# Re-phasing of the hand-placed SBUF layout: shifted weight slots, the large scratch region, and the two borrowed high-part weight buffers

A Trainium2 kernel in raw Bass, reviewed for correctness before it was run.

## The reference

~~~python
import jax, jax.numpy as jnp
from jax import lax
import numpy as np
D_MODEL = 1024
BATCH = 1
SEQ = 512
DEPTH = 2
CHUNK = 64
N_EVEN = (DEPTH + 1) // 2
N_ODD = DEPTH // 2
LRU_WIDTH = 512
LRU_BLOCKS = 8
LRU_BLOCK = LRU_WIDTH // LRU_BLOCKS
LRU_CONV = 4
LRU_C = 8.0
SB_HEADS = 8
SB_HEAD_DIM = 64
SB_WIDTH = SB_HEADS * SB_HEAD_DIM
SB_QBLOCK = 128
EVEN_IN = 2 * LRU_WIDTH + 3 * SB_WIDTH
EVEN_MIX = LRU_WIDTH + SB_WIDTH
SW_HEADS = 16
SW_KV_HEADS = 4
SW_GROUPS = SW_HEADS // SW_KV_HEADS
SW_HEAD_DIM = 64
SW_WINDOW = 128
SW_WINDOW_CHUNKS = SW_WINDOW // CHUNK
ODD_IN = (SW_HEADS + 2 * SW_KV_HEADS) * SW_HEAD_DIM
ROPE_THETA = 10000.0
D_FF = 2816
FFN_CONV = 3
RMS_EPS = 1e-6
kernel_name = "hybrid_rglru_stickbreak_swa_convffn"
def rms_norm(x, g):
    xf = x.astype(jnp.float32)
    y = xf * lax.rsqrt(jnp.mean(xf * xf, axis=-1, keepdims=True) + RMS_EPS) * g.astype(jnp.float32)
    return y.astype(x.dtype)
def causal_dwconv(x, w, b):
    K = w.shape[0]
    S = x.shape[1]
    xp = jnp.pad(x, ((0, 0), (K - 1, 0), (0, 0)))
    y = xp[:, 0:S] * w[0]
    for k in range(1, K):
        y = y + xp[:, k:k + S] * w[k]
    return y + b
def rope(x, pos):
    half = x.shape[-1] // 2
    inv = ROPE_THETA ** (-jnp.arange(half, dtype=jnp.float32) / half)
    ang = pos.astype(jnp.float32)[..., None] * inv
    cos = jnp.cos(ang)[:, :, None, :]
    sin = jnp.sin(ang)[:, :, None, :]
    xf = x.astype(jnp.float32)
    x1, x2 = xf[..., :half], xf[..., half:]
    return jnp.concatenate([x1 * cos - x2 * sin, x2 * cos + x1 * sin], axis=-1).astype(x.dtype)
def rglru(x, w_a, b_a, w_x, b_x, lam):
    B, S, W = x.shape
    xf = x.astype(jnp.float32)
    xb = xf.reshape(B, S, LRU_BLOCKS, LRU_BLOCK)
    r = jax.nn.sigmoid(jnp.einsum('bsnc,ncd->bsnd', xb, w_a.astype(jnp.float32)) + b_a).reshape(B, S, W)
    i = jax.nn.sigmoid(jnp.einsum('bsnc,ncd->bsnd', xb, w_x.astype(jnp.float32)) + b_x).reshape(B, S, W)
    log_a = -LRU_C * r * jax.nn.softplus(-lam.astype(jnp.float32))
    a = jnp.exp(log_a)
    u = jnp.sqrt(-jnp.expm1(2.0 * log_a)) * (i * xf)
    def combine(left, right):
        a1, b1 = left
        a2, b2 = right
        return a1 * a2, a2 * b1 + b2
    _, h = lax.associative_scan(combine, (a, u), axis=1)
    return h.astype(x.dtype)
def stick_breaking(q, k, v):
    B, S, _ = q.shape
    q = q.reshape(B, S, SB_HEADS, SB_HEAD_DIM).transpose(0, 2, 1, 3)
    k = k.reshape(B, S, SB_HEADS, SB_HEAD_DIM).transpose(0, 2, 1, 3)
    v = v.reshape(B, S, SB_HEADS, SB_HEAD_DIM).transpose(0, 2, 1, 3)
    nqb = S // SB_QBLOCK
    qb = q.reshape(B, SB_HEADS, nqb, SB_QBLOCK, SB_HEAD_DIM).transpose(2, 0, 1, 3, 4)
    starts = jnp.arange(nqb, dtype=jnp.int32) * SB_QBLOCK
    key_pos = jnp.arange(S, dtype=jnp.int32)
    scale = SB_HEAD_DIM ** -0.5
    def one_block(args):
        q_blk, start = args
        z = jnp.einsum('bhqd,bhsd->bhqs', q_blk, k).astype(jnp.float32) * scale
        t = start + jnp.arange(SB_QBLOCK, dtype=jnp.int32)
        mask = key_pos[None, :] < t[:, None]
        sp = jnp.where(mask, jax.nn.softplus(z), 0.0)
        log_w = jax.nn.log_sigmoid(z) - (lax.cumsum(sp, axis=3, reverse=True) - sp)
        w = jnp.where(mask, jnp.exp(log_w), 0.0)
        return jnp.einsum('bhqs,bhsd->bhqd', w.astype(v.dtype), v)
    o = lax.map(one_block, (qb, starts))
    return o.transpose(1, 0, 3, 2, 4).reshape(B, S, SB_WIDTH)
def even_mixer(h, w_in, conv_w, conv_b, w_a, b_a, w_x, b_x, lam, w_out):
    u = h @ w_in
    o1 = LRU_WIDTH
    o2 = o1 + LRU_WIDTH
    o3 = o2 + SB_WIDTH
    o4 = o3 + SB_WIDTH
    xr, gr, q, k, v = u[..., :o1], u[..., o1:o2], u[..., o2:o3], u[..., o3:o4], u[..., o4:]
    xr = causal_dwconv(xr, conv_w, conv_b)
    y_a = rglru(xr, w_a, b_a, w_x, b_x, lam) * jax.nn.gelu(gr, approximate=True)
    y_b = stick_breaking(q, k, v)
    return jnp.concatenate([y_a, y_b], axis=-1) @ w_out
def odd_mixer(h, positions, w_qkv, sinks, w_o):
    B, S, _ = h.shape
    nc = S // CHUNK
    u = h @ w_qkv
    nq = SW_HEADS * SW_HEAD_DIM
    nk = SW_KV_HEADS * SW_HEAD_DIM
    q = rope(u[..., :nq].reshape(B, S, SW_HEADS, SW_HEAD_DIM), positions)
    k = rope(u[..., nq:nq + nk].reshape(B, S, SW_KV_HEADS, SW_HEAD_DIM), positions)
    v = u[..., nq + nk:].reshape(B, S, SW_KV_HEADS, SW_HEAD_DIM)
    q = q.reshape(B, nc, CHUNK, SW_KV_HEADS, SW_GROUPS, SW_HEAD_DIM)
    k = k.reshape(B, nc, CHUNK, SW_KV_HEADS, SW_HEAD_DIM)
    v = v.reshape(B, nc, CHUNK, SW_KV_HEADS, SW_HEAD_DIM)
    pad = SW_WINDOW_CHUNKS - 1
    kp = jnp.pad(k, ((0, 0), (pad, 0), (0, 0), (0, 0), (0, 0)))
    vp = jnp.pad(v, ((0, 0), (pad, 0), (0, 0), (0, 0), (0, 0)))
    k_band = jnp.concatenate([kp[:, i:i + nc] for i in range(SW_WINDOW_CHUNKS)], axis=2)
    v_band = jnp.concatenate([vp[:, i:i + nc] for i in range(SW_WINDOW_CHUNKS)], axis=2)
    scores = jnp.einsum('bcqkgd,bcskd->bckgqs', q, k_band).astype(jnp.float32) * (SW_HEAD_DIM ** -0.5)
    band_chunk = jnp.arange(nc)[:, None] - pad + jnp.arange(SW_WINDOW_CHUNKS)[None, :]
    valid = jnp.repeat(band_chunk >= 0, CHUNK, axis=1)
    scores = jnp.where(valid[None, :, None, None, None, :], scores, jnp.finfo(jnp.float32).min)
    sink = sinks.astype(jnp.float32).reshape(SW_KV_HEADS, SW_GROUPS)[None, None, :, :, None, None]
    sink = jnp.broadcast_to(sink, scores.shape[:-1] + (1,))
    p = jax.nn.softmax(jnp.concatenate([scores, sink], axis=-1), axis=-1)[..., :-1]
    o = jnp.einsum('bckgqs,bcskd->bcqkgd', p.astype(v.dtype), v_band)
    return o.reshape(B, S, nq) @ w_o
def conv_ffn(h, w_up, conv_w, conv_b, w_down):
    u = causal_dwconv(h @ w_up, conv_w, conv_b)
    g, val = u[..., :D_FF], u[..., D_FF:]
    return (jax.nn.gelu(g, approximate=True) * val) @ w_down
def setup_inputs(seed: int = 0) -> dict:
    key = jax.random.key(seed)
    ks = jax.random.split(key, 24)
    f32 = jnp.float32
    def nrm(k, shape, fan_in):
        return jax.random.normal(k, shape, f32) * (fan_in ** -0.5)
    def small(k, shape, s=0.01):
        return jax.random.normal(k, shape, f32) * s
    x = jax.random.normal(ks[0], (BATCH, SEQ, D_MODEL), f32)
    positions = jnp.broadcast_to(jnp.arange(SEQ, dtype=jnp.int32)[None, :], (BATCH, SEQ))
    even_w_in = nrm(ks[1], (N_EVEN, D_MODEL, EVEN_IN), D_MODEL)
    even_conv_w = nrm(ks[2], (N_EVEN, LRU_CONV, LRU_WIDTH), LRU_CONV)
    even_conv_b = small(ks[3], (N_EVEN, LRU_WIDTH))
    lru_w_a = nrm(ks[4], (N_EVEN, LRU_BLOCKS, LRU_BLOCK, LRU_BLOCK), LRU_BLOCK)
    lru_b_a = small(ks[5], (N_EVEN, LRU_BLOCKS, LRU_BLOCK))
    lru_w_x = nrm(ks[6], (N_EVEN, LRU_BLOCKS, LRU_BLOCK, LRU_BLOCK), LRU_BLOCK)
    lru_b_x = small(ks[7], (N_EVEN, LRU_BLOCKS, LRU_BLOCK))
    a_c = jax.random.uniform(ks[8], (N_EVEN, LRU_WIDTH), f32, minval=0.9, maxval=0.999)
    a0 = a_c ** (1.0 / LRU_C)
    lru_lambda = jnp.log(a0) - jnp.log1p(-a0)
    even_w_out = nrm(ks[9], (N_EVEN, EVEN_MIX, D_MODEL), EVEN_MIX)
    odd_w_qkv = nrm(ks[10], (N_ODD, D_MODEL, ODD_IN), D_MODEL)
    odd_sinks = small(ks[11], (N_ODD, SW_HEADS), 0.5)
    odd_w_o = nrm(ks[12], (N_ODD, SW_HEADS * SW_HEAD_DIM, D_MODEL), SW_HEADS * SW_HEAD_DIM)
    ffn_w_up = nrm(ks[13], (DEPTH, D_MODEL, 2 * D_FF), D_MODEL)
    ffn_conv_w = nrm(ks[14], (DEPTH, FFN_CONV, 2 * D_FF), FFN_CONV)
    ffn_conv_b = small(ks[15], (DEPTH, 2 * D_FF))
    ffn_w_down = nrm(ks[16], (DEPTH, D_FF, D_MODEL), D_FF)
    norm_mix_pre = 1.0 + small(ks[17], (DEPTH, D_MODEL), 0.05)
    norm_mix_post = 1.0 + small(ks[18], (DEPTH, D_MODEL), 0.05)
    norm_ffn_pre = 1.0 + small(ks[19], (DEPTH, D_MODEL), 0.05)
    norm_ffn_post = 1.0 + small(ks[20], (DEPTH, D_MODEL), 0.05)
    return {"x": x, "positions": positions,
            "even_w_in": even_w_in, "even_conv_w": even_conv_w, "even_conv_b": even_conv_b,
            "lru_w_a": lru_w_a, "lru_b_a": lru_b_a, "lru_w_x": lru_w_x, "lru_b_x": lru_b_x,
            "lru_lambda": lru_lambda, "even_w_out": even_w_out,
            "odd_w_qkv": odd_w_qkv, "odd_sinks": odd_sinks, "odd_w_o": odd_w_o,
            "ffn_w_up": ffn_w_up, "ffn_conv_w": ffn_conv_w, "ffn_conv_b": ffn_conv_b, "ffn_w_down": ffn_w_down,
            "norm_mix_pre": norm_mix_pre, "norm_mix_post": norm_mix_post,
            "norm_ffn_pre": norm_ffn_pre, "norm_ffn_post": norm_ffn_post}
def reference(x, positions, even_w_in, even_conv_w, even_conv_b, lru_w_a, lru_b_a, lru_w_x, lru_b_x,
              lru_lambda, even_w_out, odd_w_qkv, odd_sinks, odd_w_o, ffn_w_up, ffn_conv_w, ffn_conv_b,
              ffn_w_down, norm_mix_pre, norm_mix_post, norm_ffn_pre, norm_ffn_post):
    for layer in range(DEPTH):
        j = layer // 2
        h = rms_norm(x, norm_mix_pre[layer])
        if layer % 2 == 0:
            m = even_mixer(h, even_w_in[j], even_conv_w[j], even_conv_b[j], lru_w_a[j], lru_b_a[j],
                           lru_w_x[j], lru_b_x[j], lru_lambda[j], even_w_out[j])
        else:
            m = odd_mixer(h, positions, odd_w_qkv[j], odd_sinks[j], odd_w_o[j])
        x = x + rms_norm(m, norm_mix_post[layer])
        h = rms_norm(x, norm_ffn_pre[layer])
        f = conv_ffn(h, ffn_w_up[layer], ffn_conv_w[layer], ffn_conv_b[layer], ffn_w_down[layer])
        x = x + rms_norm(f, norm_ffn_post[layer])
    return x
_drawn_inputs = setup_inputs
def setup_inputs(seed=0):
    import zlib
    import numpy as np
    out = dict(_drawn_inputs(seed))
    spreads = {}
    factors = {'lru_b_a': 38.337, 'lru_b_x': 28.481, 'odd_sinks': 8.0, 'ffn_conv_b': 3.924}
    for name, (base, spread) in spreads.items():
        noise = np.random.default_rng([zlib.crc32(name.encode()), seed]).standard_normal(out[name].shape)
        drawn = base * np.exp(spread * noise) if base else spread * noise
        out[name] = __import__('jax').numpy.asarray(drawn.astype(out[name].dtype))
    for name, factor in factors.items():
        out[name] = (out[name] * factor).astype(out[name].dtype)
    return out
~~~

## The kernel before

This version passed the check below.

Parts that the change does not touch are left out, as marked.

~~~python
from contextlib import ExitStack
import numpy as np
import concourse.bass as bass
from concourse import mybir
F32 = mybir.dt.float32
F32R = mybir.dt.float32r
BF16 = mybir.dt.bfloat16
I32 = mybir.dt.int32
ALU = mybir.AluOpType
ACT = mybir.ActivationFunctionType
AX = mybir.AxisListType
P = 128
T = 512
D = 1024
DT = D // P
TT = T // P
LRU = 512
LT = LRU // P
HD = 64
SB_HEADS = 8
PAIRS = SB_HEADS // 2
F = 2816
FT = F // P
CHUNK = 64
NCH = T // CHUNK
KV = 4
EPS = 1e-6
SCALE = HD ** -0.5
RING = 3
UK = 8
DOWN_K = [(0, 8), (8, 16), (16, FT)]
WIDE_K = [(0, 4), (4, 8), (8, 12), (12, 16), (16, 20), (20, FT)]
WIDE_TAIL = 4
N_IN, N_OUT, N_UP, N_DOWN, N_QKV = 10, 4, FT, 4 * len(DOWN_K), 6
U_IN = 0
U_OUT = [N_IN, 0]
U_UP = [U_OUT[0] + N_OUT, 0]
U_DOWN = [U_UP[0] + N_UP, 0]
U_QKV = U_DOWN[0] + N_DOWN
U_OUT[1] = U_QKV + N_QKV
U_UP[1] = U_OUT[1] + N_OUT
U_DOWN[1] = U_UP[1] + N_UP
N_UNITS = U_DOWN[1] + N_DOWN
G_SHIFT = N_DOWN - 4
HALF = T // 2
N_BOUNDARY = 3
V_CONV = 64
V_CONVB, V_BA, V_BX, V_LAM = V_CONV + 16, V_CONV + 20, V_CONV + 24, V_CONV + 28
V_ROWS0 = V_LAM + 4
V_ROWSF = 4 * 2 * FT
def group_of(u):
    shift = 0
    for layer in range(2):
        if u >= U_DOWN[layer] + N_DOWN:
            shift += G_SHIFT
        elif u >= U_DOWN[layer]:
            return U_DOWN[layer] - shift + (u - U_DOWN[layer]) // len(DOWN_K)
    return u - shift
G_QKV = group_of(U_QKV)
G_OUT1 = group_of(U_OUT[1])
U_V = U_QKV + 2
ROPE_UNITS = [U_QKV + j for j in (0, 1, 3, 4, 5)]
U_LAST_OUT = U_OUT[1] + 3
U_OUT_END = U_OUT[0] + N_OUT - 1
OWN_SLOT = U_UP + [U_LAST_OUT, U_OUT_END]
SW_STEPS = 2 * KV
SHIFTED = {2, 7, U_UP[0] + 1, U_QKV, U_QKV + 1, U_QKV + 2, U_UP[1] + 1, *(U_DOWN[0] + 9 + c for c in range(3))}
SHIFT = 320
SLOT_PAD = 512
HALVED = {U_UP[0], U_UP[0] + 1, U_QKV, U_QKV + 1, U_UP[1], U_UP[1] + 1}
def post_squares(bi):
    return 8 * bi
def post_sums(bi):
    return (0, 12, 12 + 8)[bi]
def last_square(bi, h):
    return 6 + h if bi == 1 else 4 + 3 * h
def pre_sums(p):
    return (DT - 1) * p
def a_halves(bi):
    return (0, 3, 4)[bi]
def full_tiles(bi):
    return (0, 1, 4)[bi]
def evacuated(g):
    return g + 1 - N_IN if g < G_QKV else g + 1 - N_IN - N_QKV
def slot(u):
    if u in OWN_SLOT:
        return RING + OWN_SLOT.index(u)
    return (u - sum(u > x for x in OWN_SLOT)) % RING
def buffer(u):
    return RING + len(OWN_SLOT) + slot(u) if u in SHIFTED else slot(u)
def slot_before(u):
    return max((v for v in range(u) if slot(v) == slot(u)), default=-1)
def loaded_at(u):
    return 16 * sum(slot(v) == slot(u) for v in range(2, u + 1))
def build(nc, io, out):
    es = ExitStack()
    def sem(name):
        return es.enter_context(nc.semaphore(name))
    base = (nc.sbuf_base + 31) // 32 * 32
    where = [base]
    def at(name, shape, dt, offset):
        return nc.alloc_sbuf_tensor_at(name, shape, dt, offset=offset)
    def size(shape, dt):
        n = 2 if dt == BF16 else 4
        for s in shape[1:]:
            n *= s
        return (n + 31) // 32 * 32
    def begin_at(r):
        where[0] += (r - where[0]) % 512
    def place(name, shape, dt):
        t = at(name, shape, dt, where[0])
        where[0] += size(shape, dt)
        return t
    w_raw, w_lo, w_hi = [], [], []
    for s in range(RING):
        w_lo.append(at(f"w_lo{s}", [P, UK, 2, P], F32R, where[0]))
        w_raw.append(place(f"w_raw{s}", [P, UK, 2, P], F32))
        w_hi.append(place(f"w_hi{s}", [P, UK, 2, P], F32R))
        where[0] += SLOT_PAD
    x_at = where[0]
    x = place("x", [P, DT, T], F32)
    m_at = where[0]
    m = at("m", [P, DT, T], F32, m_at)
    hx_hi = place("hx_hi", [P, DT, T], F32R)
    hx_lo_f32 = at("hx_lo_f32", [P, DT, T], F32, where[0])
    hx_lo = place("hx_lo", [P, DT, T], F32R)
    const = place("const", [P, 2 * P + 2], F32)
    ident, ones = (const[:, P * i:P * i + P] for i in range(2))
    inv_freq, rope_sign = const[:, 2 * P:2 * P + 1], const[:, 2 * P + 1:2 * P + 2]
    nearest = place("nearest", [P, T], F32)
    vec = place("vec", [P, V_ROWS0 + 2 * V_ROWSF], F32)
    nlam = place("nlam", [P, LT], F32)
    plam = place("plam", [P, LT], F32)
    narrow = place("narrow", [P, 10, 8], F32)
    std = place("std", [P, TT], F32)
    rcol = place("rcol", [P, TT], F32)
    sink = place("sink", [P, 8], F32)
    nsink = place("nsink", [P, 8], F32)
    sink_row = place("sink_row", [P, 16], F32)
    rbc = place("rbc", [P, T], F32)
    tables_at = where[0]
    cos_t = place("cos_t", [P, T], F32)
    sin_t = place("sin_t", [P, T], F32)
    sumsq_at = where[0]
    sumsq = place("sumsq", [P, T], F32)
    tmp0 = where[0]
    ug = place("ug", [P, T], F32)
    uv = place("uv", [P, T], F32)
    cg = place("cg", [P, T], F32)
    cv = place("cv", [P, T], F32)
    begin_at(128)
    g0 = where[0]
    big0 = g0 + 320
    g_hi = place("g_hi", [P, FT, T], F32R)
    g_lo = place("g_lo", [P, FT, T], F32R)
    where[0] += big0 - g0
    assert where[0] <= nc.sbuf_usable_end, (where[0], nc.sbuf_usable_end)
    sq = [at(f"sq{b}", [P, T], F32, tmp0 + (0, 2, 3)[b] * T * 4) for b in range(3)]
    class big:
        at_ = big0
    def inbig(name, shape, dt):
        t = at(name, shape, dt, big.at_)
        big.at_ += size(shape, dt)
        assert big.at_ <= where[0], name
        return t
    SPAN = sum(T - P * j for j in range(TT))
    ROWS_AT = {3: 0, 2: T, 0: 2 * T - P, 1: 2 * T}
    KEYS_AT = {j: ROWS_AT[TT - 1 - j] for j in range(TT)}
    yb_hi = inbig("yb_hi", [P, LT, T], F32R)
    yb_lo = inbig("yb_lo", [P, LT, T], F32R)
    v0 = inbig("v0", [P, TT, LRU], F32)
    q_at = big.at_
    qT = inbig("qT", [P, LT, T], F32)
    K_AT = [big.at_, sumsq_at, tmp0 + 2 * T * 4, tmp0 + 3 * T * 4]
    kT = [inbig("kT0", [P, T], F32), sumsq] + [at(f"kT{2 + i}", [P, T], F32, tmp0 + (2 + i) * T * 4) for i in range(2)]
    sig = [inbig(f"sig{e}", [P, 2 * SPAN], F32) for e in range(2)]
    keep, taken = ([t[:, SPAN * i:SPAN * i + SPAN] for t in sig] for i in range(2))
    w_keys = keep
    warm = at("warm", [P, HALF], F32, big0)
    lru0 = big.at_
    xc = inbig("xc", [P, LT, T], F32)
    ya_hi = at("ya_hi", [P, LT, T], F32R, big.at_)
    lru_a = at("lru_a", [P, LT, T], F32, big.at_)
    lru_r = inbig("lru_r", [P, LT, T], F32)
    ya_lo = at("ya_lo", [P, LT, T], F32R, big.at_)
    lru_i = inbig("lru_i", [P, LT, T], F32)
    gr = at("gr", [P, LT, T], F32, big.at_)
    xc_sw = at("xc_sw", [P, LT, T], F32, big.at_)
    lru_th = inbig("lru_th", [P, LT, T], F32)
    pos_i = at("pos_i", [P, T], I32, big.at_)
    assert big.at_ + T * 4 <= nc.sbuf_usable_end
    gate_w = at("gate_w", [P, 2, LT, P], F32, tables_at)
    ang, turns, angc = (at(n, [P, T], F32, big0 + (24 + i) * T * 4) for i, n in enumerate(("ang", "turns", "angc")))
    for layer in range(2):
        own_at = big0 + (1 + layer) * DT * T * 4
        w_lo.append(at(f"w_lo_x{layer}", [P, UK, 2, P], F32R, own_at))
        w_raw.append(at(f"w_raw_x{layer}", [P, UK, 2, P], F32, own_at))
        w_hi.append(at(f"w_hi_x{layer}", [P, UK, 2, P], F32R, own_at + DT * T * 4))
    shifted = []
    for s in range(RING):
        a = base + s * (2 * UK * 2 * P * 4 + SLOT_PAD) + SHIFT
        shifted.append((at(f"w_lo_s{s}", [P, UK, 2, P], F32R, a), at(f"w_raw_s{s}", [P, UK, 2, P], F32, a),
                        at(f"w_hi_s{s}", [P, UK, 2, P], F32R, a + UK * 2 * P * 4)))
    for slots, t in ((w_lo, hx_lo), (w_raw, hx_lo_f32)):
        for u in (U_LAST_OUT, U_OUT_END):
            assert OWN_SLOT.index(u) == len(slots) - RING
            slots.append(t[:, :, HALF:T].rearrange("p k (b n) -> p k b n", b=2))
    big.at_ = big0
    y_hi = inbig("y_hi", [P, DT, T], F32R)
    y_lo = inbig("y_lo", [P, DT, T], F32R)
    mix0 = big.at_
    big.at_ = mix0
    qr = inbig("qr", [P, KV, NCH, 2, CHUNK], F32)
    kk = at("kk", [P, KV, T], F32, tmp0)
    assert tmp0 + KV * T * 4 <= big0
    v1 = inbig("v1", [P, TT, KV * HD], F32)
    v1s = inbig("v1s", [P, TT, KV * HD], F32)
    rp, rsw = [], []
    for i in range(2):
        if i:
            w_hi.append(at("w_hi_o", [P, UK, 2, P], F32R, big.at_))
        rp.append([inbig(f"rp{i}{b}", [P, T], F32) for b in range(2)])
        rsw.append([inbig(f"rsw{i}{b}", [P, T], F32) for b in range(2)])
    w_hi.append(at("w_hi_e", [P, UK, 2, P], F32R, q_at))
    for lo, raw, hi in shifted:
        w_lo.append(lo)
        w_raw.append(raw)
        w_hi.append(hi)
    prob = [inbig(f"prob{b}", [P, 8, P], F32) for b in range(2)]
    probT = [inbig(f"probT{b}", [P, 8, P], F32) for b in range(2)]
    m_tok = at("m_tok", [P, TT, D], F32, m_at)
    x_tok = at("x_tok", [P, TT, D], F32, x_at)
    x_turn = at("x_turn", [P, TT * D], F32, m_at + TT * D * 4)
    last_gain = at("last_gain", [P, D], F32, tables_at)
    ps = es.enter_context(nc.psum_tensor("ps", [P, 8 * T], F32))
    def bank(b, n=1):
        return ps[:, T * b:T * (b + n)]
    OUT0_BANKS = [6, 0, 4, 2]
    def wide(w):
        return w[:].rearrange("p (k a) b n -> p k (a b n)", a=2)
    def wide_bank(half, t):
        g = group_of(U_DOWN[1])
        if half == 0:
            return bank((group_banks(g), group_banks(g) + 1, 6, 7)[t])
        return bank((group_banks(g + 2), group_banks(g + 2) + 1, turn_bank(0), turn_bank(1))[t])
    def turn_bank(i):
        return group_banks(group_of(U_DOWN[1]) + 1) + i % 2
    def tokens_of(h):
        return slice(HALF * h, HALF * h + HALF)
    def halves(t):
        return t.rearrange("p (h c) -> p h c", h=2)
    def out_tile(u, b0, b):
        if u in HALVED:
            return bank(b0, 2).rearrange("p (h b c) -> p b h c", h=2, b=2)[:, b]
        return halves(bank(b0 + b))
    def group_banks(g):
        if g == G_QKV + N_QKV - 1:
            return 0
        if g >= G_OUT1:
            return (2, 0, 4)[(g - N_IN) % 3]
        if N_IN <= g < N_IN + N_OUT:
            return OUT0_BANKS[g - N_IN]
        return 2 * (g % 3) if g < N_IN else 2 * ((g - N_IN) % 3)
    def out_half_bank(u, h):
        return bank((6, 3)[h] if u == U_LAST_OUT else group_banks(group_of(u)) + h)
    S_BANKS, T_BANK, O_BANK = 4, 6, 7
    def half_bank(n):
        return n if n < 4 else 6 + n % 2
    def norm_bank(p):
        return bank(6 if p else 4)
    def norm_columns(p):
        return bank(7 if p else 5)[:, 0:TT]
    def gate_bank(g):
        return bank((0, 1, 4, 5)[g % 4])
    SB_OUT = 3
    def sb_set(h):
        return 3 * (h % 2)
    warm_ready = sem("warm_ready")
    const_in, nearest_in, vec_in, pos_in, gates_in, sink_in = (sem(n) for n in (
        "const_in", "nearest_in", "vec_in", "pos_in", "gates_in", "sink_in"))
    x_loaded = [sem(f"x_loaded{i}") for i in range(DT)]
    first_in = [sem(f"first_in{n}") for n in range(10)]
    first_hi, first_lo, pregain_in = sem("first_hi"), sem("first_lo"), sem("pregain_in")
    w_loaded = [sem(f"w_loaded{s}") for s in range(RING + len(OWN_SLOT))]
    up_first = sem("up_first")
    w_hi_done, w_lo_done, unit_done, group_evac = (sem(n) for n in (
        "w_hi_done", "w_lo_done", "unit_done", "group_evac"))
    half_mm, half_evac = sem("half_mm"), sem("half_evac")
    hx_hi_done, hx_ready, post_t, x_new, m_first = (sem(n) for n in (
        "hx_hi_done", "hx_ready", "post_t", "x_new", "m_first"))
    sq_done, sum_done, ms_mm, col_mm, log_done, rbc_done, col_log, rcol_done = (sem(n) for n in (
        "sq_done", "sum_done", "ms_mm", "col_mm", "log_done", "rbc_done", "col_log", "rcol_done"))
    psq_done, psum_done, pms_mm, plog_done, prms_done = (sem(n) for n in (
        "psq_done", "psum_done", "pms_mm", "plog_done", "prms_done"))
    ahalf_mm, ahalf_evac = sem("ahalf_mm"), sem("ahalf_evac")
    psq_last = sem("psq_last")
    setup_v, setup_a = sem("setup_v"), sem("setup_a")
    xc_swapped = sem("xc_swapped")
    xc_center, xc_tap, gate_mm, gate_act, lru_act, lru_dve = (sem(n) for n in (
        "xc_center", "xc_tap", "gate_mm", "gate_act", "lru_act", "lru_dve"))
    y_hi_done, y_ready = sem("y_hi_done"), sem("y_ready")
    ya_hi_done, ya_ready, yb_hi_done, yb_ready = (sem(n) for n in ("ya_hi_done", "ya_ready", "yb_hi_done", "yb_ready"))
    z_mm, sig_done, left_done, w_done, w_turned, w_copied, av_mm, lru_sq = (sem(n) for n in (
        "z_mm", "sig_done", "left_done", "w_done", "w_turned", "w_copied", "av_mm", "lru_sq"))
    scaled, center, tapped, gelu_done, prod_done, g_hi_done, g_ready = (sem(n) for n in (
        "scaled", "center", "tapped", "gelu_done", "prod_done", "g_hi_done", "g_ready"))
    rope_sw = [[sem(f"rope_swapped{i}{b}") for b in range(2)] for i in range(2)]
    rope_raw, rope_tables, rope_cos, rope_mul, rope_done, v_shift, v_raw = (sem(n) for n in (
        "rope_raw", "rope_tables", "rope_cos", "rope_mul", "rope_done", "v_shift", "v_raw"))
    k_copied, sinkm_done = sem("k_copied"), sem("sinkm_done")
    s_mm, smax_done, negm_done, p_done, ex_done, sw_step, pn_done, pt_mm, pt_copied, o_mm = (sem(n) for n in (
        "s_mm", "smax_done", "negm_done", "p_done", "ex_done", "sw_step", "pn_done", "pt_mm", "pt_copied", "o_mm"))
    last_gain_in, x_turned, x_tok_in, mtok_mm, mtok_sq, mtok_done = (sem(n) for n in (
        "last_gain_in", "x_turned", "x_tok_in", "mtok_mm", "mtok_sq", "mtok_done"))
    tok_sum, tok_std, tok_rms, out_done, stored = (sem(n) for n in ("tok_sum", "tok_std", "tok_rms", "out_done", "stored"))
    PHASES = [U_IN, U_OUT[0], U_UP[0], U_DOWN[0], U_QKV, U_OUT[1], U_UP[1], U_DOWN[1]]
    FFN_TAPS = V_ROWS0
    def ffn_vec(layer, what, j):
        return FFN_TAPS + V_ROWSF * layer + 2 * FT * what + j
    def gain(which, layer, i):
        c = 16 * which + 8 * layer + i
        return vec[:, c:c + 1]
    def col(c):
        return vec[:, bass.ds(c, 1)] if not isinstance(c, int) else vec[:, c:c + 1]
    def tile_(t, i):
        return t[:, bass.ds(i, 1), :].rearrange("p a t -> p (a t)") if not isinstance(i, int) else t[:, i, :]
    def sw_kw(s, c):
        return HD if s % 2 == 0 and c == 0 else P
    def by_head(t):
        return t.rearrange("p (h c) -> p h c", h=2)
    def y_tokens(t, s):
        kv, hf = s // 2, s % 2
        return t[:, 2 * kv:2 * kv + 2, HALF * hf:HALF * hf + HALF].rearrange("p g (c t) -> p g c t", t=CHUNK)
    def values_out():
        return bank(O_BANK).rearrange("p (c g t) -> p g c t", c=4, g=2)
    def split_at(layer, u):
        return {0: u + 4, 1: None, 2: None}.get(u - U_UP[layer], u + 2)
    block = es.enter_context(nc.Block())
    FIRST_K = [(0, 1), (1, 2), (2, 4), (4, 6), (6, 8)]
    LAST_PIECE = 2 * len(FIRST_K) - 2
    def first_piece(n):
        return n % 2, slice(*FIRST_K[n // 2])
    def piece_signal(n, early, done):
        return done if n >= LAST_PIECE else early
    def piece_wait(engine, n, early, done):
        if n >= LAST_PIECE:
            engine.wait_ge(done, n - LAST_PIECE + 1)
        else:
            engine.wait_ge(early, n + 1)
    def load_piece(engine, n):
        u, ks = first_piece(n)
        engine.dma_start(w_raw[u][:, ks].rearrange("p k b n -> p k (b n)"), io["even_w_in"][4 + 2 * u][:, ks]).then_inc(first_in[n], 16)
    @block.sync
    def _(sp_):
        def slot_free(u, i=None, per=0):
            if i is not None:
                sp_.wait_ge(unit_done, i * per + (u - RING + 1))
            elif slot_before(u) >= 0:
                sp_.wait_ge(unit_done, slot_before(u) + 1)
        def load(u, src, dst=None):
            sp_.dma_start(w_raw[buffer(u)][:] if dst is None else dst, src).then_inc(w_loaded[slot(u)], 16)
        def cols(w, c0):
            return w[c0 // (2 * P)]
        def whole(s, k=UK):
            return w_raw[s][:, 0:k].rearrange("p k b n -> p k (b n)")
        def load_cols(u, w, c0):
            slot_free(u)
            load(u, cols(w, c0), whole(buffer(u)))
        w_in, w_qkv = io["even_w_in"], io["odd_w_qkv"]
        order = [1024, 1536, 2048, 0, 256, 1280, 1792, 2304, 512, 768]
        def load_x(i):
            sp_.dma_start(x[:, i, :], io["x_t"][P * i:P * i + P, :]).then_inc(x_loaded[i], 16)
        load_x(0)
        load_piece(sp_, 0)
        load_piece(sp_, 1)
        load_x(1)
        load_piece(sp_, 2)
        load_piece(sp_, 3)
        for q in (2, 4, 6):
            load_x(q)
            load_piece(sp_, 2 + q)
            load_piece(sp_, 3 + q)
            load_x(q + 1)
        sp_.dma_start(const[:], io["consts"][:, 0:2 * P + 2]).then_inc(const_in, 16)
        sp_.dma_start(nearest[:], io["consts"][:, 2 * P + 2:]).then_inc(nearest_in, 16)
        sp_.dma_start(vec[:, 16:], io["vectors"][:, 16:]).then_inc(vec_in, 16)
        load_cols(2, w_in, order[2])
        sp_.dma_start(pos_i[:], io["positions"][0:1, :].broadcast_to([P, T])).then_inc(pos_in, 16)
        sp_.dma_start(sink_row[:], io["odd_sinks"][0:1, :].broadcast_to([P, 16])).then_inc(sink_in, 16)
        for g, name in enumerate(("lru_w_a", "lru_w_x")):
            wv = io[name][0].rearrange("(i a) c d -> a c i d", a=2)
            for a in range(2):
                r = HD * (a if g == 0 else 1 - a)
                sp_.dma_start(gate_w[r:r + HD, g, :, HD * a:HD * a + HD], wv[a]).then_inc(gates_in, 16)
        for u in range(3, N_IN):
            load_cols(u, w_in, order[u])
            if u == 7:
                sp_.wait_ge(xc_tap, 3 * LT)
                for a in range(2):
                    r = HD * (1 - a)
                    sp_.dma_start(xc_sw[r:r + HD], xc[HD * a:HD * a + HD]).then_inc(xc_swapped, 16)
        for layer in range(2):
            if layer == 1:
                def swap_halves(i):
                    for b in range(2):
                        sp_.wait_ge(rope_raw, 2 * i + b + 1)
                        for a in range(4):
                            c = a ^ 1
                            sp_.dma_start(rsw[i % 2][b][32 * a:32 * a + 32, :], rp[i % 2][b][32 * c:32 * c + 32, :]).then_inc(rope_sw[i % 2][b], 16)
                for j, c0 in enumerate((D, 0, D + KV * HD, 256)):
                    load_cols(U_QKV + j, w_qkv, c0)
                swap_halves(0)
                swap_halves(1)
                load_cols(U_QKV + 4, w_qkv, 512)
                load_cols(U_QKV + 5, w_qkv, 768)
                sp_.wait_ge(rope_done, 4)
                for kv in range(KV):
                    a, b = kv % 2, 1 - kv % 2
                    sp_.dma_start(kk[HD * b:HD * b + HD, kv, :], kk[HD * a:HD * a + HD, kv, :]).then_inc(k_copied, 16)
                sp_.wait_ge(v_raw, 4)
                sp_.dma_start(v1s[0:64, 1:TT, :], v1[64:128, 0:TT - 1, :]).then_inc(v_shift, 16)
                sp_.dma_start(v1s[64:128, 1:TT, :], v1[0:64, 1:TT, :]).then_inc(v_shift, 16)
                for i in (2, 3, 4):
                    swap_halves(i)
# ... lines 425 to 539 left out
    def _(act):
        def split_hi(u, k=UK, i=None, per=RING, cnt=0):
            s = slot(u)
            at_ = loaded_at(u)
            act.wait_ge(w_loaded[s], at_ if i is None else i * cnt + at_)
            act.activation(w_hi[buffer(u)][:, 0:k], w_raw[buffer(u)][:, 0:k], ACT.Copy).then_inc(w_hi_done, 1)
        def square(p, i, src):
            if i >= 2:
# ... lines 548 to 582 left out
        def first_split_hi(n):
            u, ks = first_piece(n)
            act.wait_ge(first_in[n], 16)
            act.activation(w_hi[u][:, ks], w_raw[u][:, ks], ACT.Copy).then_inc(piece_signal(n, first_hi, w_hi_done), 1)
        def first_hx_hi(i):
            act.wait_ge(x_loaded[i], 16)
# ... lines 589 to 882 left out
    def _(dve):
        def split_lo(u, k=UK, i=None):
            s = buffer(u)
            dve.wait_ge(w_hi_done, u + 1 if i is None else i * RING + (u + 1))
            dve.tensor_tensor(w_lo[s][:, 0:k], w_raw[s][:, 0:k], w_hi[s][:, 0:k], ALU.subtract).then_inc(w_lo_done, 1)
        def split_lo_part(u, k0, k1):
            s = buffer(u)
            dve.wait_ge(w_hi_done, u + 1)
            ins = dve.tensor_tensor(w_lo[s][:, k0:k1], w_raw[s][:, k0:k1], w_hi[s][:, k0:k1], ALU.subtract)
            if k1 == UK:
                ins.then_inc(w_lo_done, 1)
        def split_columns(u):
            s = buffer(u)
            dve.wait_ge(w_hi_done, u + 1)
            for b, done in enumerate((up_first, w_lo_done)):
                dve.tensor_tensor(w_lo[s][:, :, b], w_raw[s][:, :, b], w_hi[s][:, :, b], ALU.subtract).then_inc(done, 1)
        dve.memset(narrow[:, 9, 0:1], EPS)
        dve.memset(warm[:], 1.0).then_inc(warm_ready, 1)
        def first_split_lo(n):
            u, ks = first_piece(n)
            piece_wait(dve, n, first_hi, w_hi_done)
            dve.tensor_tensor(w_lo[u][:, ks], w_raw[u][:, ks], w_hi[u][:, ks], ALU.subtract).then_inc(piece_signal(n, first_lo, w_lo_done), 1)
        def first_hx_lo(i):
            dve.wait_ge(hx_hi_done, i + 1)
# ... lines 907 to 916 left out
        dve.wait_ge(first_in[0], 16)
        dve.tensor_copy(w_hi[0][:, 0:1], w_raw[0][:, 0:1]).then_inc(first_hi, 1)
        dve.wait_ge(pregain_in, 16)
        first_hx_lo(0)
# ... lines 921 to 1334 left out
    def _(pe):
# ... lines 1336 to 1352 left out
        def weights(u, k, b):
            s = buffer(u)
            return w_hi[s][:, k, b, :], w_lo[s][:, k, b, :]
        def columns(u, ks, src, b0, k_first=0, k_last=UK - 1, koff=0, signal_first=False, hooks=None):
            for b in range(2):
# ... lines 1358 to 1365 left out
        def tokens(u, b0, hooks):
            s = buffer(u)
            for t in range(TT):
                dst = ps[:, T * b0 + 256 * t:T * b0 + 256 * t + 256]
                tt = slice(P * t, P * t + P)
                for k in range(UK):
                    if (t, k) in hooks:
                        hooks[t, k]()
                    r = [w[s][:, k].rearrange("p b n -> p (b n)") for w in (w_hi, w_lo)]
                    last = three(dst, hx_hi[:, k, tt], hx_lo[:, k, tt], r[0], r[1], k == 0, k == UK - 1)
            return last
# ... lines 1377 to 1437 left out
        def half(n, between=None):
# ... lines 1439 to 1443 left out
            if u in (2, 7):
                for t in (2 * b, 2 * b + 1):
                    tt = slice(P * t, P * t + P)
                    for k in range(UK):
                        if between:
                            between(UK * (t % 2) + k)
                        r = [w[buffer(u)][:, k].rearrange("p b n -> p (b n)") for w in (w_hi, w_lo)]
                        last = three(dst[:, 256 * (t % 2):256 * (t % 2) + 256], hx_hi[:, k, tt], hx_lo[:, k, tt], r[0], r[1], k == 0, k == UK - 1)
            else:
# ... lines 1453 to 1663 left out
        def wide_part(half, t, c):
            u = U_DOWN[1] + len(WIDE_K) * half + c
            k0, k1 = WIDE_K[c]
            r_hi, r_lo = wide(w_hi[buffer(u)]), wide(w_lo[buffer(u)])
            for k in range(k0, k1):
                last = three(wide_bank(half, t), g_hi[:, k, P * t:P * t + P], g_lo[:, k, P * t:P * t + P],
# ... lines 1670 to 1814 left out
_INS = ["positions", "lru_w_a", "lru_w_x", "odd_sinks", "norm_ffn_post"]
_VECTORS = ["norm_mix_pre", "norm_mix_post", "norm_ffn_pre", "norm_ffn_post", "even_conv_w", "even_conv_b",
# ... lines 1817 to 1841 left out
def kernel(**inputs):
# ... lines 1843 to 1847 left out
    for name in _INS + list(laid_out):
        a = np.ascontiguousarray(laid_out[name] if name in laid_out else inputs[name])
        arrays[f"in_{name}"] = a
        io[name] = nc.dram_tensor(f"in_{name}", a.shape, mybir.dt.from_np(a.dtype), kind="ExternalInput").ap()
    out = nc.dram_tensor("out", (1, T, D), F32, kind="ExternalOutput").ap()
# ... lines 1853 to 1856 left out
~~~

## The change

The change retunes the byte phase at which hand-placed buffers start. The shifted ring slots move from 320 to 128 bytes past the slot start. The scratch region `big0` is tied to the same constant, so it starts `SHIFT` after the gated activations `g_hi`. The borrowed high-part buffers `w_hi_o` and `w_hi_e` are moved back by `SHIFT`, so that they take the 128-mod-512 phase of `g0` while their neighbours take that of `big0`.

~~~diff
--- before.py
+++ after.py
@@ -64,9 +64,9 @@
 U_OUT_END = U_OUT[0] + N_OUT - 1
 OWN_SLOT = U_UP + [U_LAST_OUT, U_OUT_END]
 SW_STEPS = 2 * KV
 SHIFTED = {2, 7, U_UP[0] + 1, U_QKV, U_QKV + 1, U_QKV + 2, U_UP[1] + 1, *(U_DOWN[0] + 9 + c for c in range(3))}
-SHIFT = 320
+SHIFT = 128
 SLOT_PAD = 512
 HALVED = {U_UP[0], U_UP[0] + 1, U_QKV, U_QKV + 1, U_UP[1], U_UP[1] + 1}
 def post_squares(bi):
     return 8 * bi
@@ -149,9 +149,9 @@
     cg = place("cg", [P, T], F32)
     cv = place("cv", [P, T], F32)
     begin_at(128)
     g0 = where[0]
-    big0 = g0 + 320
+    big0 = g0 + SHIFT
     g_hi = place("g_hi", [P, FT, T], F32R)
     g_lo = place("g_lo", [P, FT, T], F32R)
     where[0] += big0 - g0
     assert where[0] <= nc.sbuf_usable_end, (where[0], nc.sbuf_usable_end)
@@ -217,12 +217,12 @@
     v1s = inbig("v1s", [P, TT, KV * HD], F32)
     rp, rsw = [], []
     for i in range(2):
         if i:
-            w_hi.append(at("w_hi_o", [P, UK, 2, P], F32R, big.at_))
+            w_hi.append(at("w_hi_o", [P, UK, 2, P], F32R, big.at_ - SHIFT))
         rp.append([inbig(f"rp{i}{b}", [P, T], F32) for b in range(2)])
         rsw.append([inbig(f"rsw{i}{b}", [P, T], F32) for b in range(2)])
-    w_hi.append(at("w_hi_e", [P, UK, 2, P], F32R, q_at))
+    w_hi.append(at("w_hi_e", [P, UK, 2, P], F32R, q_at - SHIFT))
     for lo, raw, hi in shifted:
         w_lo.append(lo)
         w_raw.append(raw)
         w_hi.append(hi)
~~~

## The check

The check is the build for the chip, then a run in the instruction-level simulator with its race detector on. The run must end, and the outputs must be finite and agree with the reference within bounds. The ways it can end:

A. it passes
B. a data race: two accesses to the same memory (SBUF, PSUM or DRAM) that nothing orders, a PSUM bank conflict among them
C. a semaphore race: a wait that different increments can meet, or an increment or clear that is not ordered with a wait and can change what the wait sees
D. deadlock or hang: instructions wait on each other for ever, whether the build finds the cycle, the simulator stops, or the run times out
E. NaN or inf turns up in an output or on the way
F. wrong values: finite, but they differ from the reference by more than the check allows
G. a read of memory that was never written or still holds another tile's data, or an access out of bounds
H. the build refuses the kernel: no space, an operand or instruction that the hardware rules do not allow, or a check of the builder such as low-precision accumulation
I. the chip stops the program with an error

## The review, before the run

No instruction, wait or increment changes. Only addresses move, so semaphore counts stay as they were in the passing version. The question is which byte ranges now overlap, and whether the existing waits order their users.

**Ring slots, safe.** A slot is 8192 + 8192 + 512 = 16896 bytes. A shifted pair covers [128, 16512) of its slot, inside the pad. Shifted and plain buffers of one slot already overlapped, and `slot_free` waits on `unit_done` of the slot's previous unit.

**Space and alignment, safe.** `begin_at(128)` gives g0 ≡ 128 mod 512, so `big0` ≡ 256. The region is 90112 bytes, and its end drops by 192 bytes. Both layer maps end at exactly 90112, so the `inbig` asserts hold. All offsets remain multiples of 32.

**`g_hi`/`g_lo` against the scratch region, safe.** `w_raw_x0` still touches g tiles 8 to 12, and the angle buffers still touch `g_lo` tiles 2 to 5. These are the same tiles as with 320.

**`kk`, safe.** It ends before `g0`, so before `big0`.

**`w_hi_e`, doubtful.** The layer 0 offsets from `big0` are:
- `yb_hi` 0, `yb_lo` 8192, `v0` 16384–24576.
- `qT` 24576–32768, `kT0` from 32768.

Before the change, `w_hi_e` was exactly `qT`. Now `q_at - SHIFT` places it at 24448–32640. Its first 128 bytes, `[:, 0, 0, 0:32]`, lie on the last 128 bytes of `v0`, which are token tile 3, columns 480:512, in head 7.

The old location needed only the last score matmul to be finished with `qT`. The new one also needs the last value matmul to be finished with `v0`, and that comes later in the stick-breaking chain.

**`w_hi_e` against the first up-projection unit, worst.** `own_at = big0 + (1 + layer) * DT * T * 4` puts `w_raw_x0`/`w_lo_x0` at 16384–24576 and `w_hi_x0` at 32768–40960. The old `w_hi_e` filled the gap between them exactly. Now 24448–24576 belongs both to `w_hi_e` and to `w_raw_x0[:, 7, 1, 96:128]`.

`U_UP[0]` has its own slot, so `slot_before` is -1 and `slot_free` gives no wait on the output projection. `split_at` implies that units `U_UP[0]` to `U_UP[0]+3` are split before the up loop. Splits are counted in unit order by `w_hi_done`. `U_UP[0]` should therefore be loaded and split while the output units still run.

Three accesses then meet on those 128 bytes: the sync DMA into `w_raw_x0`, ScalarE's `split_hi(U_OUT_END)` into `w_hi_e`, and TensorE reading `w_hi_e` for `U_OUT_END`. `split_lo` also writes the same bytes in place. The old waits had no reason to order these pairs. As the Trainium skill's architecture overview says, engines run independently and only semaphores order them. Only a hidden wait of the `U_UP[0]` load on `unit_done` of `U_OUT_END`, or on something that follows it, would close this, and that would defeat the prefetch.

**`w_hi_o`, doubtful.** The layer 1 offsets are `rsw0` 61440–65536 and `rp1` from 65536. The new `w_hi_o` starts at 65408, on `rsw[0][1][:, 480:512]`. Buffers alternate by `i % 2` over five rope units. Set 1 is last used at i = 3, but set 0 is used again at i = 4.

The old placement required rope unit 3 to be finished; the new one requires unit 4. `split_hi` itself waits only for `w_loaded`. Whether a later softmax step orders it is not visible.

**`U_UP[1]`, safe.** Its raw part is at 32768–40960 and its high part at 49152–57344, away from `w_hi_o`.

**Numerics.** Unchanged if the bytes are intact. If the overlap were somehow ordered, but with the overwritten bytes still to be used, 32 weight columns would be corrupt and the values wrong.

Least trust: `w_hi.append(at("w_hi_e", [P, UK, 2, P], F32R, q_at - SHIFT))`.

A 15%, B 75%, C 1%, D 1%, E 1%, F 5%, G 1%, H 1%, I 0%.

Forecast: B

## The result

The version failed with a data race.

~~~text
RaceCondition: Single-core race (core 0)
WRITE(w_hi_e_141) without proper synchronization with prior op WRITE(w_raw_x0_112) that updates w_loaded3 to 16, but this WRITE only waited on w_loaded3 >= 0. The prior op is SDMA packets on HWDGE queue of SP (qSPDynamicHW) engines 0,1,2,3,4,5,6,7,8,9,10,11,12,13,14,15 (#41 on engine 0).
Prior Instruction I-207 :  SP DMACopy wait:S[av_mm]>=4 out=[dt.float32@w_raw_x0_112_set:[[2048, 128], [1, 2048]]] in=[dt.float32@in_ffn_w_up_set:[[2048, 128], [1, 2048]]] queue=qSPDynamicHW mode=Copy oob_is_err=True cce_op=AluOpType.bypass single_packet=False ant_dge_precooked=True  update:S[w_loaded3]+=16
Current Instruction I-829 : ACT Activation wait:S[w_loaded6]>=16 out=[dt.float32r@w_hi_e_141_set:[[2048, 128], [1, 2048]]] in=[dt.float32@hx_lo_f32_61_set+256:[[4096, 128], [512, 8], [1, 256]], 0, 1, 0] func=ActivationFunctionType.Copy  update:S[w_hi_done]++1
~~~

## The repair

A later version passed the same check. Against the failing version:

~~~diff
--- before.py
+++ after.py
@@ -184,19 +184,19 @@
     lru_r = inbig("lru_r", [P, LT, T], F32)
     ya_lo = at("ya_lo", [P, LT, T], F32R, big.at_)
     lru_i = inbig("lru_i", [P, LT, T], F32)
     gr = at("gr", [P, LT, T], F32, big.at_)
     xc_sw = at("xc_sw", [P, LT, T], F32, big.at_)
     lru_th = inbig("lru_th", [P, LT, T], F32)
     pos_i = at("pos_i", [P, T], I32, big.at_)
     assert big.at_ + T * 4 <= nc.sbuf_usable_end
     gate_w = at("gate_w", [P, 2, LT, P], F32, tables_at)
-    ang, turns, angc = (at(n, [P, T], F32, big0 + (24 + i) * T * 4) for i, n in enumerate(("ang", "turns", "angc")))
+    ang, turns, angc = (at(n, [P, T], F32, big0 + (12 + i) * T * 4) for i, n in enumerate(("ang", "turns", "angc")))
     for layer in range(2):
         own_at = big0 + (1 + layer) * DT * T * 4
         w_lo.append(at(f"w_lo_x{layer}", [P, UK, 2, P], F32R, own_at))
         w_raw.append(at(f"w_raw_x{layer}", [P, UK, 2, P], F32, own_at))
         w_hi.append(at(f"w_hi_x{layer}", [P, UK, 2, P], F32R, own_at + DT * T * 4))
     shifted = []
     for s in range(RING):
         a = base + s * (2 * UK * 2 * P * 4 + SLOT_PAD) + SHIFT
         shifted.append((at(f"w_lo_s{s}", [P, UK, 2, P], F32R, a), at(f"w_raw_s{s}", [P, UK, 2, P], F32, a),
@@ -215,19 +215,19 @@
     assert tmp0 + KV * T * 4 <= big0
     v1 = inbig("v1", [P, TT, KV * HD], F32)
     v1s = inbig("v1s", [P, TT, KV * HD], F32)
     rp, rsw = [], []
     for i in range(2):
         if i:
             w_hi.append(at("w_hi_o", [P, UK, 2, P], F32R, big.at_ - SHIFT))
         rp.append([inbig(f"rp{i}{b}", [P, T], F32) for b in range(2)])
         rsw.append([inbig(f"rsw{i}{b}", [P, T], F32) for b in range(2)])
-    w_hi.append(at("w_hi_e", [P, UK, 2, P], F32R, q_at - SHIFT))
+    w_hi.append(at("w_hi_e", [P, UK, 2, P], F32R, big0 + 20 * T * 4 + SHIFT))
     for lo, raw, hi in shifted:
         w_lo.append(lo)
         w_raw.append(raw)
         w_hi.append(hi)
     prob = [inbig(f"prob{b}", [P, 8, P], F32) for b in range(2)]
     probT = [inbig(f"probT{b}", [P, 8, P], F32) for b in range(2)]
     m_tok = at("m_tok", [P, TT, D], F32, m_at)
     x_tok = at("x_tok", [P, TT, D], F32, x_at)
     x_turn = at("x_turn", [P, TT * D], F32, m_at + TT * D * 4)
~~~

## Which parts matter

Each of these was run through the same check:

- only the part of the repair at lines 193 to 193 (from `ang, turns, angc = (at(n, [P, T], F32, big0 + (24 + i) * T * 4) for i,`) of the failing version: failed with a data race, as before
- only the part of the repair at lines 224 to 224 (from `w_hi.append(at("w_hi_e", [P, UK, 2, P], F32R, q_at - SHIFT))`) of the failing version: failed with a data race ("RaceCondition: Single-core race (core 0) / WRITE(ang_108) without proper synchronization with prior op READ(w_hi_e_141) which is DVE instruction #149, but this WRITE is only synchronized with DVE instructions through #144. / Prior Instruction I-2172 : DVE TensorTensor wait:S[w_hi_done]>=14 out=[dt.float32r@hx_lo_62_set+256:[[4096, 128], [512, 8], [1, 256]]] in=[dt.float32@hx_lo_f32_61_set+256:[[4096, 128], [512, 8], [1, 256]], dt.float32r@w_hi_e_141_set:[[2048, 128], [1, 2048]]] op=AluOpType.subtract  update:S[w_lo_done]++1")

## Why

The fault is the line `w_hi.append(at("w_hi_e", [P, UK, 2, P], F32R, q_at - SHIFT))`. It moves a buffer that had no room to move.

Offsets from `big0`, in bytes per partition:

- `w_raw_x0` and `w_lo_x0` start at `own_at` = 1 * 8 * 512 * 4 = 16384 and end at 24576.
- `w_hi_x0` starts 16384 bytes after `own_at` and covers 32768 to 40960.
- `q_at` is 24576, after `yb_hi`, `yb_lo` and `v0` at 8192 bytes each.

The gap between the two parts of the first up-projection unit is therefore 24576 to 32768, exactly 8192 bytes. `w_hi_e` is 8192 bytes and used to fill it. At `q_at - SHIFT` it covers 24448 to 32640, so its first 128 bytes are the last 128 of `w_raw_x0`. A shift forward would have hit `w_hi_x0` instead.

The two users are independent. With these constants `U_OUT_END` is unit 13 and `U_UP[0]` is unit 14. `OWN_SLOT` puts unit 14 in slot 3 and unit 13 in slot 6.

The load of unit 14 into `w_raw_x0` waits for `av_mm` to reach 4 and increments `w_loaded3`. ScalarE's split of unit 13 reads `hx_lo_f32`, waits for `w_loaded6` to reach 16 and writes `w_hi_e`. The message says this write had waited on `w_loaded3 >= 0` only, that is, not at all. Unit 14's own split is the one that waits for slot 3, and it follows in unit order. Two writes to the same bytes are unordered.

The repair line for `w_hi_e` removes this. `big0 + 20 * T * 4 + SHIFT` is offset 41088, which is 128 past the end of `w_hi_x0`, and the buffer ends at 49280. It no longer touches `w_raw_x0`. This cures the fault, since the shared bytes are gone and no wait was added.

That line alone still fails, on a new pair. `ang` started at 24 * 2048 = 49152, so its first 128 bytes lie under the end of the new `w_hi_e`. The run reports `WRITE(ang_108)` against the subtract that reads `w_hi_e`. Moving the three angle buffers to `big0 + 12 * T * 4` puts them at 24576 to 30720, in the gap that `w_hi_e` left.

The angle line alone fails as before, because it leaves `w_hi_e` on `w_raw_x0`. Both lines are needed: the `w_hi_e` line removes the original race, the angle line the overlap that the `w_hi_e` line creates.

The remaining edits of the change, `SHIFT = 128`, `big0 = g0 + SHIFT` and `w_hi_o` at `big.at_ - SHIFT`, stand in the passing version. None of them is a fault on its own. `w_hi_o` does overlap `rsw[0][1]` by 128 bytes, and the passing run shows that this overlap is ordered.

A smaller repair would be to put `w_hi_e` back at `q_at`, which fills the gap again. That gives up the intended 128-mod-512 phase, as the printed repair also does (it lands at 384 mod 512), and was not run.

The evidence does not settle whether the overlap of the failing `w_hi_e` with the last 128 bytes of `v0` would also have been reported, since only the first race is shown. The new `w_hi_e` also shares space with `sig0` and `sig1`. The passing run shows that sharing to be ordered, but the waits that do so are not printed.

## On a chip

Harm is likely on a chip, though not run there: depending on which write lands last, 32 columns of one k slice of the high part of unit 13 are replaced by raw weights of unit 14, or the reverse, and the projection of the overwritten unit comes out wrong with no error. This rests on the addresses in the code and on the Trainium skill's architecture overview, which treats unsynchronised access to the same memory as a real hazard. If the load happened to land after unit 13 had been fully used, no harm would show.

## The review in hindsight

The review was right, in letter and in place. The deciding step was laying out both parts of `w_raw_x0`/`w_hi_x0` from `own_at` and seeing that "The old `w_hi_e` filled the gap between them exactly". It then named the very pair in the message: the sync DMA into `w_raw_x0` and ScalarE's `split_hi(U_OUT_END)` into `w_hi_e`.

It also left one condition open, a hidden wait of the load on `unit_done` of `U_OUT_END`. The message shows that the load's own wait is on `av_mm` instead.

The doubt about `w_hi_o` was sound as arithmetic, since the 128 bytes of `rsw[0][1]` really are shared. The repaired version keeps that address and passes, so the overlap is ordered. The review rated it doubtful rather than wrong, which was fair.

## What to carry to other kernels

When a hand-placed buffer is moved by even a few bytes, list the byte ranges of everything on both sides of it, aliases from other phases included. A buffer that exactly fills a gap cannot be shifted either way without sharing bytes with a neighbour; unless that sharing is shown to be ordered, it needs a new home. Recheck that new home in the same way: here the relocated buffer ran 128 bytes into `ang`, and the `w_hi_e` line of the repair alone raced there. Existing waits were chosen for the old overlaps and may not order the new ones: here the one with `w_hi_o` was ordered and the one with `w_hi_e` was not.
